# A change to a kernel

A Trainium2 kernel in raw Bass. Each change is traced through the code before it is run; then its result is given, and at the end why.

## The inputs

From the reference program:

~~~python
D_MODEL = 1024
BATCH = 1
SEQ = 512
DEPTH = 2
SSM_GROUP = 16
N_GROUPS = D_MODEL // SSM_GROUP
SSM_STATE = 64
N_HEADS = 16
HEAD_DIM = D_MODEL // N_HEADS
ATTN_DIM = N_HEADS * HEAD_DIM
D_FF = 4 * D_MODEL
Q_BLOCK = 128
N_A_LAYERS = DEPTH // 2
N_B_LAYERS = DEPTH - N_A_LAYERS
RMS_EPS = 1e-6
DT_MIN = 1e-3
DT_MAX = 1e-1
DEPTH_2 = 1
MEM_LEN = 256
DIFF_HEADS = 8
DIFF_HEAD_DIM = 64
DIFF_V_DIM = 2 * DIFF_HEAD_DIM
DIFF_QK_WIDTH = DIFF_HEADS * 2 * DIFF_HEAD_DIM
DIFF_WIDTH = DIFF_HEADS * DIFF_V_DIM
CONV_WIDTH = D_MODEL
CONV_K = 3
MEM_HEADS = 4
MEM_HEAD_DIM = 256
MEM_WIDTH = MEM_HEADS * MEM_HEAD_DIM
N_BRANCH = 3
D_FF_2 = 4 * D_MODEL
NORM_EPS = 1e-6
MASK_VALUE = -1e30
SPLIT_SIZES = (DIFF_QK_WIDTH, DIFF_QK_WIDTH, DIFF_WIDTH, 3 * CONV_WIDTH, MEM_WIDTH, N_BRANCH * D_MODEL)
SPLIT_POINTS = tuple(int(v) for v in np.cumsum(SPLIT_SIZES)[:-1])
PROJ_WIDTH = int(sum(SPLIT_SIZES))
_drawn_inputs = setup_inputs
def setup_inputs(seed=0):
    out = dict(first_inputs(seed))
    for name, value in second_inputs(seed + 1).items():
        if name != "x":
            out[name + "_2"] = value
    return out
def setup_inputs(seed=0):
    import zlib
    import numpy as np
    out = dict(_drawn_inputs(seed))
    spreads = {}
    factors = {'ssm_a_re': 64.0,
     'norm_mem_g_2': 8.0,
     'q_norm_g_2': 6.577,
     'k_norm_g_2': 6.163,
     'lam_k1_2': 2.997,
     'lam_q2_2': 24.141,
     'lam_k2_2': 64.0,
     'subln_g_2': 11.855,
     'mq_norm_g_2': 8.0,
     'mk_norm_g_2': 8.0,
     'norm_mlp_g_2': 3.802}
    for name, (base, spread) in spreads.items():
        noise = np.random.default_rng([zlib.crc32(name.encode()), seed]).standard_normal(out[name].shape)
        drawn = base * np.exp(spread * noise) if base else spread * noise
        out[name] = __import__('jax').numpy.asarray(drawn.astype(out[name].dtype))
    for name, factor in factors.items():
        out[name] = (out[name] * factor).astype(out[name].dtype)
    return out
~~~

## The kernel

This version passes the check below. Parts that the changes do not touch are left out, as marked.

~~~python
import math
from contextlib import ExitStack
import numpy as np
import concourse.bass as bass
from concourse import mybir
F32 = mybir.dt.float32
F32R = mybir.dt.float32r
ACT = mybir.ActivationFunctionType
ALU = mybir.AluOpType
AX = mybir.AxisListType
P = 128
D = 1024
L = 512
KC = D // P
TB = L // P
# ... lines 16 to 35 left out
STAGES = [("glu", 16)]
# ... lines 37 to 44 left out
FIRST, COUNT, NSLAB = {}, dict(STAGES), 0
for _n, _c in STAGES:
    FIRST[_n] = NSLAB
    NSLAB += _c
RAW = 4
MEM_SLABS, MEM_PAIRS, MEM_ROWS = 16, 8, 4
VECS = ["mlp0", "mix1", "kv", "mlp1", "final", "mix_2", "memg", "mlp_2", "cw0", "cw1", "cw2", "bg0", "bg1", "bg2"]
COLS = ["bf", "qg", "kg", "sub", "mq0", "mq1", "mk0", "mk1", "sgn"]
# ... lines 53 to 55 left out
class Slab:
    def __init__(self, at, idx, it, body):
        self.at, self.idx, self.it, self.body = at, idx, it, body
    def done(self, d=0):
        n = self.at + d + 1
        return n if self.it is None else self.it * self.body + n
    def raw_full(self, d=0):
        n = 16 * ((self.at + d) // RAW + 1)
        return n if self.it is None else self.it * (16 * self.body // RAW) + n
# ... lines 65 to 70 stand in the diff
    def up(self, sem, by=1):
        self.n[sem] = self.n.get(sem, 0) + by
        return self.now(sem)
    def now(self, sem, d=0):
        n = self.n.get(sem, 0) + d
        return n if self.it is None or not self.per.get(sem) else self.it * self.per[sem] + n
def loop(eng, cnt, times, per):
    before = {s: cnt.n.get(s, 0) for s in per}
    with eng.Fori(0, times) as it:
        cnt.it, cnt.per = it, per
        yield it
        cnt.it, cnt.per = None, {}
# ... lines 83 to 85 left out
def slabs(eng, cnt, name, per, body=4, peel=0):
    first, count = FIRST[name], COUNT[name]
# ... lines 88 to 99 left out
def two_blocks(nc, a):
    ctx = ExitStack()
    base = 16512
    KB = 1024
    def at(name, off, shape, dt=F32):
        return nc.alloc_sbuf_tensor_at(name, [P] + list(shape), dt, offset=base + off)
# ... lines 106 to 111 left out
    XH, XL = at("x_hi", P1 * KB, [KC, L], F32R), at("x_lo", (P1 + 16) * KB, [KC, L], F32R)
    AH, AL = at("a_hi", P2 * KB, [KC, L], F32R), at("a_lo", (P2 + 16) * KB, [KC, L], F32R)
    QH, QL = at("q_hi", P3 * KB, [KC, L], F32R), at("q_lo", (P3 + 16) * KB, [KC, L], F32R)
    KH, KL = at("k_hi", P4 * KB, [KC, L], F32R), at("k_lo", (P4 + 16) * KB, [KC, L], F32R)
    VH2, VL2 = at("v2_hi", P2 * KB, [TB, D], F32R), at("v2_lo", (P2 + 16) * KB, [TB, D], F32R)
    NE = TB * (TB + 1) // 2 * P
# ... lines 118 to 127 left out
    D_E = [at(f"dif_e{i}", (48 + 5 * i) * KB, [NE]) for i in range(2)]
# ... lines 129 to 145 left out
    S = ss("ssm_s", G * NK * 4, [G, NK])
# ... lines 147 to 181 left out
    RB = sm("rms", [L])
    T, T2, SQ, ACC, PSQ = (sm(n, [L]) for n in ("t", "t2", "sq", "acc", "psq"))
    VAL = at("val", (P2 + 28) * KB, [L])
    ident = sm("ident", [P])
    onesr, bo64 = sm("ones", [P], F32R), sm("ones64", [P], F32R)
# ... lines 187 to 193 stand in the diff
    vec = {n: VECT[:, i, :] for i, n in enumerate(VECS)}
    col = {n: COLT[:, i:i + 1] for i, n in enumerate(COLS)}
    lamv = at("lam_v", (P4 + 31) * KB, [4 * HD])
    mx, sums, rs = sm("mx", [2, TB]), sm("sums", [2, TB]), sm("rs", [2, TB])
    lam2, nlam, epsc = sm("lam2", [2]), sm("nlam", [1]), sm("epsc", [len(PERS) + 1])
    vec["final_mix"] = sm("final_mix", [KC])[:]
    MBUF = (T, VAL, at("val2", (P2 + 24) * KB, [L]), at("val3", (P2 + 30) * KB, [L]))
# ... lines 201 to 213 left out
    with ctx:
        LIN = [pb("lin0"), pb("lin1")]
# ... lines 216 to 219 left out
        TRP = ctx.enter_context(nc.psum_tensor("tr", [P, 2 * 512], F32))
        TR = [TRP[:, 0:512], TRP[:, 512:1024], pb("tr2")]
        AUX = TR[2]
# ... lines 223 to 237 left out
        s_used, s_evac = sem("slab_used"), sem("slab_evac")
        s_x, s_hid = sem("x_ready"), sem("hid_ready")
        s_t, s_h = sem("t_ready"), sem("h_ready")
# ... lines 241 to 243 left out
        s_ss, s_ms, s_v, s_rt = sem("sumsq_ready"), sem("meansq_ready"), sem("var_ready"), sem("root_ready")
        s_sig, s_sq, s_tp = sem("sig_ready"), sem("square_ready"), sem("transposed")
        s_const = sem("consts_ready")
        s_sqh = sem("square_hi")
# ... lines 248 to 251 left out
        s_ph, s_pl, s_o, s_oh = sem("probs_hi"), sem("probs_lo"), sem("attn_out"), sem("attn_hi")
# ... lines 253 to 279 left out
        def _(sp):
# ... lines 281 to 320 left out
            def z_load(h):
                sp.wait_ge(s_zd[h], 16 * CH)
                sp.dma_start(ZB[:, h * KC // ZP:(h + 1) * KC // ZP, :],
                             a["z"][h * D // ZP:(h + 1) * D // ZP].rearrange("(n p) t -> p n t", p=P)).then_inc(s_zb[h], 16)
# ... lines 325 to 340 left out
            def forget_rows(pair, par):
# ... lines 342 to 347 left out
                for r, (dst, src) in enumerate(((FQB, FPH), (FQB, FPL), (FKB, FNH), (FKB, FNL))):
                    sp.dma_start(dst[f + r:f + r + 1, par, :].bitcast(F32), src[h:h + 1, :].bitcast(F32)).then_inc(s_frow[par], 16)
            qkv0 = FIRST["fox_qkv"]
            first, last = (qkv0 + 6) // RAW * RAW, -(-(qkv0 + 30) // RAW) * RAW
# ... lines 352 to 367 left out
        def _(pe):
            c = Counts()
            def linear(sl, xh, xl, cols=L, mid=None, ready=None, mid_at=3):
                b = (sl.at) % 2
                pe.wait_ge(s_lo, sl.done())
                if sl.at >= 2:
                    pe.wait_ge(s_evac, sl.done(-2))
                out = LIN[b][:, 0:cols]
# ... lines 376 to 382 stand in the diff
                    nc.tensor.matmul(out, WH[:, b, w], xl[:, k, 0:cols], start=False, stop=False)
                    last = nc.tensor.matmul(out, WL[:, b, w], xh[:, k, 0:cols], start=False, stop=(k == KC - 1))
                last.then_inc(s_used, 1)
            def mean_square(cols=L, wait=True):
                pe.wait_ge(s_ss, c.up(s_ss))
                nc.tensor.matmul(AUX[:, 0:cols], onesd, ACC[:, 0:cols], start=True, stop=True).then_inc(s_ms, 1)
            def chunks(n=KC, per=1):
                x0 = c.now(s_x)
                c.up(s_x, n)
                return lambda k: x0 + per * (k + 1)
            def stage(name, xh, xl, cols=L, ready=None, norm=False, mid=None, mid_at=3):
                first = ready is not None
                second = None
                for sl in slabs(pe, c, name, {}, peel=int(first)):
# ... lines 397 to 401 left out
                    first = False
            mem_at = [0]
            def memory(n):
                for i in range(mem_at[0], mem_at[0] + n):
                    slab, k = divmod(i, KC)
                    pair, half = divmod(slab, 2)
                    bank = MB_OF[pair]
                    if k == 0:
                        pe.wait_ge(s_mw[slab % RAW], 16 * (slab // RAW + 1))
# ... lines 411 to 468 left out
            def within(b):
                pe.wait_ge(s_mt[b % 2], 16 * CH * (b // 2 + 1))
                if WB[b] in MB_OF:
                    pe.wait_ge(s_mread, max(p for p in range(MEM_PAIRS - 1) if MB_OF[p] is WB[b]) + 1)
# ... lines 473 to 505 left out
            def glu_part(sl, chunks_of):
# ... lines 507 to 513 left out
                if chunks_of[-1] == KC - 1:
                    last.then_inc(s_used, 1)
# ... lines 516 to 523 left out
            def mlp(name):
                ready = chunks()
                hid0 = c.now(s_hid)
                buf = [(AH, AL), (QH, QL)]
                for part in ("up0", "up1", "down0", "up2", "down1", "up3", "down2", "down3"):
                    q = int(part[-1])
                    if part[:-1] == "up":
                        stage(f"{name}.{part}", XH, XL, L, ready, True)
                        ready = None
# ... lines 533 to 537 left out
            def to_keys(name, xh, xl, cols=L, blocks=TB, first=None, behind=None):
                def turn(t, x_seen):
                    pe.wait_ge(s_x, x_seen)
                    for b in range(blocks):
                        last = nc.tensor.transpose(TR[0][:, b * P:(b + 1) * P], t[:, b * P:(b + 1) * P], ident[:])
                    last.then_inc(s_tp, 1)
                before = None
                for sl in slabs(pe, c, name, {s_x: 4}, peel=1):
# ... lines 546 to 552 stand in the diff
                    c.up(s_x)
                def last_turn():
                    pe.wait_ge(s_evac, FIRST[name] + COUNT[name])
                    turn(T2, c.now(s_x, -1))
                return last_turn
            stage("fox_f", AH, AL, L, chunks(2 * KC, 2))
# ... lines 559 to 580 left out
            def causal_values(out, vh, vl, ph, pl, cols):
                for kb in range(TB):
# ... lines 583 to 585 left out
                    dst = out[:, kb * P:L]
# ... lines 587 to 619 left out
            def fox_o_part(sl, chunks_of):
# ... lines 621 to 630 left out
                if chunks_of[-1] == KC - 1:
                    last.then_inc(s_used, 1)
# ... lines 633 to 669 left out
            for i in range(2, COUNT["fox_o"]):
                linear(Slab(FIRST["fox_o"] + i, i, None, 0), QH, QL)
            mlp("mlp2")
            def final_mean_squares():
                pe.wait_ge(s_xcomb, 1)
                nc.tensor.matmul(AUX[:], onesd, SQ[:], start=True, stop=True).then_inc(s_ms, 1)
                nc.tensor.matmul(TR[1][:], onesd, ACC[:], start=True, stop=True).then_inc(s_ms, 1)
            def square_sums(out, ones, hi, start=True, stop=True):
# ... lines 678 to 697 stand in the diff
                    for i, qb in enumerate(bank):
                        n, q = (qb + 1) * P, slice(qb * P, (qb + 1) * P)
                        nc.tensor.matmul(CS[qb], QH[rows, h, q], KH[rows, h, 0:n], start=(i == 0), stop=False)
                        nc.tensor.matmul(CS[qb], QH[rows, h, q], KL[rows, h, 0:n], start=False, stop=False)
                        nc.tensor.matmul(CS[qb], QL[rows, h, q], KH[rows, h, 0:n], start=False, stop=False)
# ... lines 703 to 705 left out
                    last.then_inc(s_sc, 1)
            dif_x0 = c.now(s_x)
            def first_scores():
                pe.wait_ge(s_x, dif_x0 + 2 * KC + 1)
                dif_scores(0, 0)
# ... lines 711 to 718 stand in the diff
                square_sums(AUX, onesr, HSQH)
            for h in range(DH):
                linear(Slab(FIRST["conv"] + 3 * h, 3 * h, None, 0), XH, XL, mid=head_mean_square if h else tail, mid_at=2 if h else 3)
                linear(Slab(FIRST["conv"] + 3 * h + 1, 3 * h + 1, None, 0), XH, XL)
                if h == 0:
                    pe.wait_ge(s_x, c.now(s_x))
                causal_transposes(D_E[0])
# ... lines 726 to 766 left out
            def mem_scores(h):
                for qb in range(TB):
                    q = slice(qb * P, (qb + 1) * P)
                    for j in range(2):
                        ch = 2 * h + j
                        nc.tensor.matmul(MS[qb], KH[:, ch, q], MKH[:, ch, :], start=(j == 0), stop=False)
                        nc.tensor.matmul(MS[qb], KH[:, ch, q], MKL[:, ch, :], start=False, stop=False)
                        last = nc.tensor.matmul(MS[qb], KL[:, ch, q], MKH[:, ch, :], start=False, stop=(j == 1))
# ... lines 775 to 787 stand in the diff
                if h + 1 < MH:
                    pe.wait_ge(s_x, mem_x0 + 2 * (h + 2))
                    mem_scores(h + 1)
                for qb in range(TB):
                    pe.wait_ge(s_p, c.up(s_p))
                    for kb in range(MB):
                        last = nc.tensor.transpose(TR[kb][:, qb * P:(qb + 1) * P], M_E[:, qb, kb * P:(kb + 1) * P], ident[:])
# ... lines 795 to 812 left out
        def _(act):
            c = Counts()
            def split_hi(sl):
                if sl.at + 2 >= NSLAB: return
                b, r = (sl.at + 2) % 2, (sl.at + 2) % RAW
                act.wait_ge(s_raw[r], sl.raw_full(2))
                if sl.at >= 0:
                    act.wait_ge(s_used, sl.done())
                nc.scalar.activation(WH[:, b, :], raw[:, r, :], ACT.Copy).then_inc(s_hi, 1)
            def f32(ap):
                return ap.bitcast(F32)
            def hi(dst, src, scale=1.0):
                nc.scalar.activation(dst, src, ACT.Copy, scale=scale).then_inc(s_h, 1)
            def root(y, ms, per=D, ready=s_ms):
                act.wait_ge(ready, c.up(ready))
                i = PERS.index(per) if per else len(PERS)
                nc.scalar.activation(y, ms, ACT.Abs_reciprocal_sqrt, bias=epsc[:, i:i + 1]).then_inc(s_rt, 1)
                c.up(s_rt)
            def root_and_half_square(y, ms, t, per):
                root(y, ms, per)
                act.wait_ge(s_rt, c.now(s_rt))
                nc.scalar.activation(t, y, ACT.Square, scale=0.5 ** 0.5).then_inc(s_rt, 1)
                c.up(s_rt)
            act.dma_start(T2[:, 0:5 * G], a["ssm_s"]).then_inc(s_in[0], 16)
# ... lines 837 to 840 left out
            for dst, name in ((Cre, "c_re"), (Cim, "c_im")):
                act.dma_start(dst[:], a[name]).then_inc(s_in[4], 16)
# ... lines 843 to 846 left out
            for h in range(2):
                g = slice(h * G // 2, (h + 1) * G // 2)
                nc.scalar.activation(USQ[:, g, :], U[:, g, :], ACT.Square).then_inc(s_usq, 1)
            def mem_read(p):
# ... lines 851 to 855 left out
                nc.scalar.activation(mem_stage[p], MB_OF[p][:], ACT.Copy).then_inc(s_mread, 1)
            top, bot = slice(0, NS), slice(NS, P)
            act.wait_ge(s_pow, 1)
            for first, x, y in ((0, XT, YT), (1, XTP, YTP)):
                if first:
                    act.wait_ge(s_in[2], 16)
                    act.wait_ge(s_me, 16)
                    for k in range(KC):
                        nc.scalar.activation(ME[:, k, :], ME[:, k, :], ACT.Copy, scale=vec["memg"][:, k:k + 1]).then_inc(s_mex, 1)
                j = slice(first, first + CH)
                nc.scalar.activation(x[top], LR[top, j, :], ACT.Copy).then_inc(s_xt, 1)
                nc.scalar.activation(x[bot], LI[bot, j, :], ACT.Copy).then_inc(s_xt, 1)
                nc.scalar.activation(y[top], LI[top, j, :], ACT.Copy, scale=-1.0).then_inc(s_xt, 1)
                nc.scalar.activation(y[bot], LR[bot, j, :], ACT.Copy).then_inc(s_xt, 1)
# ... lines 870 to 941 left out
            def mlp(name, next_gain, squares=False):
                buf = (AH, QH)
# ... lines 944 to 962 left out
            def keys(name, dst, blocks=TB, behind=None):
                for sl in slabs(act, c, name, {s_tp: 4}, peel=int(behind is not None)):
                    split_hi(sl)
                    if behind is not None and sl.idx == 0:
                        behind()
                    act.wait_ge(s_tp, c.up(s_tp))
                    hi(dst[:, 0:blocks, bass.ds(sl.chunk() * P, P)], TR[0][:, 0:blocks * P].rearrange("p (b d) -> p b d", b=blocks))
# ... lines 970 to 975 left out
            def fox_q_hi(j):
                act.wait_ge(s_evac, fox_slab(j).done())
                for par in range(2):
                    hi(FQB[HALF[par], par, :], T[HALF[par], :])
                    nc.scalar.activation(FQA[HALF[par], par, :], T[HALF[par], :], ACT.Copy).then_inc(s_dup, 1)
            def fox_k_hi(j):
                act.wait_ge(s_evac, fox_slab(j).done())
                for par in range(2):
                    hi(FKA[HALF[par], par, :], T[HALF[par], :])
                    nc.scalar.activation(FKA[HALF[1 - par], par, :], T[HALF[par], :], ACT.Copy).then_inc(s_dup, 1)
# ... lines 986 to 993 left out
            def causal_exps(E, comp=0):
                for bank in BANKS:
                    act.wait_ge(s_mx, c.up(s_mx))
                    for qb in bank:
                        nc.scalar.activation(E[:, E_OFF[qb]:E_OFF[qb] + (qb + 1) * P], CS[qb], ACT.Exp, bias=mx[:, comp, qb:qb + 1],
                                             accum_out=sums[:, comp, qb:qb + 1]).then_inc(s_e, 1)
            def causal_hi(dst):
                act.wait_ge(s_tp, c.up(s_tp))
                for bank, n in ((0, L), (1, L), (2, 2 * P)):
                    nc.scalar.activation(dst[:, bank * L:bank * L + n], TR[bank][:, 0:n], ACT.Copy).then_inc(s_ph, 1)
            FOLD = (SQ, PSQ)
            def fox_fold(par):
                act.wait_ge(s_o, c.up(s_o))
                nc.scalar.activation(FOLD[par][0:HD, :], TR[0][HD:P, :], ACT.Copy).then_inc(s_fold, 1)
            def fox_out(par, ch):
                act.wait_ge(s_sum, 2 * ch + par + 1)
                nc.scalar.activation(QH[HALF[par], ch, :], ACC[HALF[par], :], ACT.Copy).then_inc(s_oh, 1)
# ... lines 1011 to 1040 left out
            def residual_hi(name, g):
                for sl in slabs(act, c, name, {}):
                    split_hi(sl)
                    act.wait_ge(s_evac, sl.done())
                    hi(row(XH, sl.chunk()), row(R, sl.chunk()), gain(g, sl.chunk()))
            act.wait_ge(s_v, c.up(s_v))
            nc.scalar.activation(lam2[:], lam2[:], ACT.Exp).then_inc(s_rt, 1)
            c.up(s_rt)
            residual_hi("fox_o", "mlp1")
            act.wait_ge(s_gfm, 1)
            mlp("mlp2", (("final_mix", XH),), True)
# ... lines 1052 to 1082 stand in the diff
            for h in range(DH):
                conv = [Slab(FIRST["conv"] + 3 * h + i, 3 * h + i, None, 0) for i in range(3)]
                if h:
                    causal_exps(D_E[1], 1)
                    root_and_half_square(ACC[:], AUX[:], T2[:], 2 * HD)
                    dif_out(h - 1)
                split_hi(conv[0])
                split_hi(conv[1])
                causal_hi(D_PH)
                if h + 1 < DH:
                    causal_exps(D_E[0], 0)
                split_hi(conv[2])
# ... lines 1095 to 1103 stand in the diff
                if i == 0:
                    act.wait_ge(s_evac, FIRST["conv"] + COUNT["conv"])
                    act.wait_ge(s_o, c.now(s_o))
                    act.wait_ge(s_mst, 16 * MEM_PAIRS)
                    act.dma_start(MX[:], a["mem"]).then_inc(s_memin, 16)
# ... lines 1109 to 1114 left out
            def mixed(name, b):
                for sl in slabs(act, c, name, {s_mg: 2}, peel=1):
                    split_hi(sl)
                    if sl.idx % 2 == 0:
                        act.wait_ge(s_evac, sl.done())
                        nc.scalar.activation(SQ[:], T[:], ACT.Sigmoid, bias=gain(b, sl.chunk(2))).then_inc(s_sig, 1)
# ... lines 1121 to 1130 left out
            def conv_out():
                act.wait_ge(s_krt, 1)
                for sl in slabs(act, c, "conv_o", {s_mg: 2, s_kt: 1, s_km: 1, s_kn: 1}):
                    split_hi(sl)
                    h = sl.chunk(4)
                    if sl.idx % 2 == 0:
                        act.wait_ge(s_evac, sl.done())
                        nc.scalar.activation(SQ[:], T[:], ACT.Sigmoid, bias=gain("bg1", sl.chunk(2))).then_inc(s_sig, 1)
                    else:
                        c.up(s_mg)
                    if sl.idx % 4 == 0:
                        act.wait_ge(s_kt, c.up(s_kt))
                        nc.scalar.activation(KSQ[:], heads(KR, h), ACT.Square).then_inc(s_ksq, 1)
                    if sl.idx % 4 == 1:
                        for mb in range(MB):
                            v = bass.ds(h * 2 * P, 2 * P) if not isinstance(h, int) else slice(2 * h * P, 2 * (h + 1) * P)
                            nc.scalar.activation(MVH[:, mb, v], VR[:, mb, v], ACT.Copy, scale=KEYR[:, mb:mb + 1]).then_inc(s_vhi, 1)
                    if sl.idx % 4 == 2:
                        act.wait_ge(s_km, c.up(s_km))
                        nc.scalar.activation(KACC[:], AUX[:, 0:ML], ACT.Abs_reciprocal_sqrt, bias=epsc[:, 1:2]).then_inc(s_kroot, 1)
                    if sl.idx % 4 == 3:
                        act.wait_ge(s_kn, c.up(s_kn))
                        nc.scalar.activation(heads(MKH, h), heads(KR, h), ACT.Copy).then_inc(s_khi, 1)
            conv_out()
            def mem_exps():
                for qb in range(TB):
                    if qb % 2 == 0:
# ... lines 1158 to 1164 stand in the diff
                for kb in range(MB):
                    nc.scalar.activation(M_PH[:, kb, :], TR[kb][:], ACT.Copy).then_inc(s_ph, 1)
                if h + 1 < MH:
                    mem_exps()
                split_hi(Slab(FIRST["mem_g"] + 2 * h + 1, 2 * h + 1, None, 0))
                for j in range(2):
                    act.wait_ge(s_o, c.up(s_o))
                    nc.scalar.activation(KH[:, 2 * h + j, :], MO[j][:], ACT.Copy).then_inc(s_oh, 1)
            act.wait_ge(s_evac, FIRST["mem_g"] + COUNT["mem_g"])
# ... lines 1174 to 1182 left out
        def _(dve):
            c = Counts()
            TT, STT, TS = nc.vector.tensor_tensor, nc.vector.scalar_tensor_tensor, nc.vector.tensor_scalar
# ... lines 1186 to 1190 left out
            def split_lo(sl):
                if sl.at + 2 >= NSLAB: return
                b, r = (sl.at + 2) % 2, (sl.at + 2) % RAW
                dve.wait_ge(s_hi, sl.done(2))
                TT(WL[:, b, :], raw[:, r, :], f32(WH[:, b, :]), ALU.subtract).then_inc(s_lo, 1)
            def lo(dst, src, h, ready, scale=1.0):
                dve.wait_ge(s_h, c.up(s_h))
                STT(out=dst, in0=src, scalar=scale, in1=f32(h), op0=ALU.mult, op1=ALU.subtract).then_inc(ready, 1)
                c.up(ready)
# ... lines 1200 to 1204 left out
            def split_read():
                dve.wait_ge(s_x, c.now(s_x))
# ... lines 1207 to 1213 left out
            def minus_inv_rms(y, ms, cols, per):
                t = T2[:, 0:cols]
                dve.wait_ge(s_rt, c.up(s_rt, 2))
                after(STT(out=t, in0=ms, scalar=EPS * per / D, in1=t, op0=ALU.add, op1=ALU.mult))
                after(STT(out=y, in0=t, scalar=-1.5, in1=y, op0=ALU.add, op1=ALU.mult))
# ... lines 1219 to 1363 left out
            def mlp(name, next_gain):
                hid = ((AH, AL), (QH, QL))
                for part in ("up0", "up1", "down0", "up2", "down1", "up3", "down2", "down3"):
# ... lines 1367 to 1369 left out
                    for sl in slabs(dve, c, f"{name}.{part}", {s_t: 4, s_h: 4, s_hid: 4} if up else {s_h: 4 * len(next_gain), s_x: 4 * len(next_gain)} if last else {}, peel=int(part == "up0")):
                        dve.wait_ge(s_used, sl.done())
                        n = sl.chunk()
                        if up:
                            first = part == "up0" and sl.idx == 0
# ... lines 1375 to 1395 left out
            def keys(name, rb, h, l, cols=L, blocks=TB, behind=None):
                for sl in slabs(dve, c, name, {s_h: 4, s_x: 4}, peel=int(behind is not None)):
                    dve.wait_ge(s_used, sl.done())
                    TT((T, T2)[sl.idx % 2][:, 0:cols], LIN[sl.at % 2][:, 0:cols], rb, ALU.mult).then_inc(s_evac, 1)
                    split_lo(sl)
                    if behind is not None and sl.idx == 0:
                        behind()
                    s = bass.ds(sl.chunk() * P, P)
                    lo(l[:, 0:blocks, s], TR[0][:, 0:cols].rearrange("p (b d) -> p b d", b=blocks), h[:, 0:blocks, s], s_x)
# ... lines 1405 to 1453 left out
            def causal_max(comp=0):
# ... lines 1455 to 1459 left out
            def causal_lo(h, l):
                for bank, n in ((0, L), (1, L), (2, 2 * P)):
                    dve.wait_ge(s_ph, c.up(s_ph))
                    s = slice(bank * L, bank * L + n)
                    TT(l[:, s], TR[bank][:, 0:n], f32(h[:, s]), ALU.subtract).then_inc(s_pl, 1)
# ... lines 1465 to 1471 left out
            def fox_sum(par):
                dve.wait_ge(s_fold, c.up(s_fold))
                dve.wait_ge(s_x, c.now(s_x))
                TT(ACC[HALF[par], :], TR[0][0:HD, :], FOLD[par][0:HD, :], ALU.add).then_inc(s_sum, 1)
            def fox_out(par, ch):
                dve.wait_ge(s_oh, c.up(s_oh))
                TT(QL[HALF[par], ch, :], ACC[HALF[par], :], f32(QH[HALF[par], ch, :]), ALU.subtract).then_inc(s_x, 1)
# ... lines 1479 to 1511 left out
            def residual(name, g):
                for sl in slabs(dve, c, name, {s_h: 4, s_x: 4}):
                    n = sl.chunk()
                    dve.wait_ge(s_used, sl.done())
                    TT(row(R, n), row(R, n), LIN[sl.at % 2][:], ALU.add).then_inc(s_evac, 1)
# ... lines 1517 to 1538 left out
            dve.wait_ge(s_gfm, 1)
            mlp("mlp2", (("final_mix", XH, XL),))
            dve.wait_ge(s_xsum, 1)
            STT(out=SQ[:], in0=ACC[:], scalar=EPS, in1=PSQ[:], op0=ALU.mult, op1=ALU.add).then_inc(s_xcomb, 1)
            split_lo(Slab(FIRST["dif_q"], 0, None, 0))
            inv_root(RB[:], AUX[:], T2[:], EPS * EPS)
# ... lines 1545 to 1579 stand in the diff
                refine(PSQ[:], TR[1][:], ACC[:], EPS)
            keys("dif_v", RB[:], VH2, VL2, behind=behind_first_values)
            def dif_probs():
                dve.wait_ge(s_e, c.up(s_e, 2 * TB))
                after(nc.vector.reciprocal(rs[:], sums[:]))
                after(TS(rs[:, 1, :], rs[:, 1, :], nlam[:], None, ALU.mult))
# ... lines 1586 to 1590 left out
            def dif_norm():
                minus_inv_rms(ACC[:], AUX[:], L, 2 * HD)
                dve.wait_ge(s_oh, c.up(s_oh))
                STT(out=T[:], in0=T[:], scalar=col["sub"], in1=ACC[:], op0=ALU.mult, op1=ALU.mult).then_inc(s_t, 1)
# ... lines 1595 to 1597 left out
            for h in range(DH):
# ... lines 1599 to 1604 left out
                dve.wait_ge(s_used, conv[0].done())
                TT(u, LIN[conv[0].at % 2][:], RB[:], ALU.mult).then_inc(s_evac, 1)
# ... lines 1607 to 1609 left out
                dve.wait_ge(s_used, conv[1].done())
                dve.wait_ge(s_evac, conv[0].done())
                TT(u, LIN[conv[1].at % 2][:], u, ALU.mult).then_inc(s_evac, 1)
# ... lines 1613 to 1621 left out
                dve.wait_ge(s_used, conv[2].done())
                TT(y, LIN[conv[2].at % 2][:], y, ALU.mult).then_inc(s_evac, 1)
                split_lo(conv[2])
                dve.wait_ge(s_evac, conv[2].done())
                TT(y, y, RB[:], ALU.mult).then_inc(s_t, 1)
# ... lines 1627 to 1630 left out
            def mixed(name, first=False):
                per = {s_sig: 2, s_mg: 2}
                for sl in slabs(dve, c, name, per):
                    dve.wait_ge(s_used, sl.done())
                    if sl.idx % 2 == 0:
                        split_read()
                        TT(T[:], LIN[sl.at % 2][:], RB[:], ALU.mult).then_inc(s_evac, 1)
# ... lines 1638 to 1641 left out
                    if first:
                        TT(row(M, n), LIN[sl.at % 2][:], SQ[:], ALU.mult).then_inc(s_evac, 1)
# ... lines 1644 to 1647 left out
                    TT(T2[:], LIN[sl.at % 2][:], SQ[:], ALU.mult).then_inc(s_evac, 1)
                    split_lo(sl)
                    dve.wait_ge(s_evac, sl.done())
                    TT(row(M, n), row(M, n), T2[:], ALU.add).then_inc(s_mg, 1)
# ... lines 1652 to 1660 left out
            def conv_out():
                for sl in slabs(dve, c, "conv_o", {s_sig: 2, s_mg: 2, s_kroot: 1, s_khi: 1, s_vhi: 2, s_step: 3}):
                    dve.wait_ge(s_used, sl.done())
                    h, n = sl.chunk(4), sl.chunk(2)
                    if sl.idx % 2 == 0:
                        split_read()
                        TT(T[:], LIN[sl.at % 2][:], RB[:], ALU.mult).then_inc(s_evac, 1)
                    else:
                        dve.wait_ge(s_sig, c.up(s_sig))
                        TT(T2[:], LIN[sl.at % 2][:], SQ[:], ALU.mult).then_inc(s_evac, 1)
                    split_lo(sl)
                    if sl.idx % 2:
                        dve.wait_ge(s_evac, sl.done())
                        TT(row(M, n), row(M, n), T2[:], ALU.add).then_inc(s_mg, 1)
# ... lines 1675 to 1677 left out
                    if sl.idx % 4 == 1:
                        for mb in range(MB):
                            v = bass.ds(h * 2 * P, 2 * P) if not isinstance(h, int) else slice(2 * h * P, 2 * (h + 1) * P)
                            dve.wait_ge(s_vhi, c.up(s_vhi))
                            STT(out=MVL[:, mb, v], in0=VR[:, mb, v], scalar=KEYR[:, mb:mb + 1], in1=f32(MVH[:, mb, v]),
                                op0=ALU.mult, op1=ALU.subtract).then_inc(s_mkv, 1)
# ... lines 1684 to 1692 left out
                    if sl.idx % 4 == 3:
                        dve.wait_ge(s_khi, c.up(s_khi))
                        TT(heads(MKL, h), heads(KR, h), f32(heads(MKH, h)), ALU.subtract).then_inc(s_mkv, 2)
            conv_out()
            def mem_max():
# ... lines 1698 to 1703 left out
            def mem_gate(i):
                sl = Slab(FIRST["mem_g"] + i, i, None, 0)
                dve.wait_ge(s_used, sl.done())
                TT(MG[i][:], LIN[sl.at % 2][:], RB[:], ALU.mult).then_inc(s_evac, 1)
                split_lo(sl)
            def mem_probs():
                dve.wait_ge(s_e, c.up(s_e, TB))
# ... lines 1711 to 1717 stand in the diff
                mem_gate(2 * h)
                if h + 1 < MH:
                    mem_max()
                for kb in range(MB):
                    dve.wait_ge(s_ph, c.up(s_ph))
                    i = TT(M_PL[:, kb, :], TR[kb][:], f32(M_PH[:, kb, :]), ALU.subtract)
                i.then_inc(s_pl, 1)
                mem_gate(2 * h + 1)
                for j in range(2):
                    dve.wait_ge(s_oh, c.up(s_oh))
                    TT(KL[:, 2 * h + j, :], MO[j][:], f32(KH[:, 2 * h + j, :]), ALU.subtract).then_inc(s_x, 1)
                    c.up(s_x)
            for n in range(KC):
                sl = Slab(FIRST["mem_o"] + n, n, None, 0)
                dve.wait_ge(s_used, sl.done())
# ... lines 1733 to 1735 left out
                TT(T2[:], LIN[sl.at % 2][:], MG[n][:], ALU.mult).then_inc(s_evac, 1)
                split_lo(sl)
                dve.wait_ge(s_evac, sl.done())
                TT(M[:, n, :], M[:, n, :], T2[:], ALU.add).then_inc(s_mg, 1)
# ... lines 1740 to 1746 left out
        def _(pool):
            c = Counts()
            g_ = nc.gpsimd
# ... lines 1750 to 1783 left out
            def lag_zero(b):
                pool.wait_ge(s_kp, 2 * (b + 1))
                lag0 = KP[0:GC, b % 2, :, CH - 1, :]
                g_.tensor_tensor(lag0, lag0, DK[0:GC, b * GB:(b + 1) * GB, :], ALU.add).then_inc(s_kd, 1)
# ... lines 1788 to 1790 left out
            for b in range(BATCHES):
# ... lines 1792 to 1802 left out
                g_.tensor_tensor(clb, clb, TC[:], ALU.add).then_inc(s_cl, 1)
# ... lines 1804 to 1811 left out
            for n in range(KC):
                pool.wait_ge(s_t, c.up(s_t))
                square_sum(R[:, n, :], n)
            pool.sem_inc(s_ss, 1)
            def residual_squares(stage):
                for n in range(KC):
                    pool.wait_ge(s_evac, FIRST[stage] + n + 1)
# ... lines 1819 to 1822 left out
            for par in range(2):
                for t in (FQB, FKB):
                    after(g_.memset(t[FROW[par]:FROW[par] + 4, par, :].bitcast(F32), 1.0))
            pool.sem_inc(s_pad, 1)
            residual_squares("mlp1.down3")
            residual_squares("fox_o")
            for n in range(1, KC):
                pool.wait_ge(s_xq, 2 * (n + 1))
                for total, squares in ((PSQ, XQG), (ACC, XQ)):
                    after(g_.tensor_tensor(total[:], squares[:, 0, :] if n == 1 else total[:], squares[:, n, :], ALU.add))
# ... lines 1833 to 1840 stand in the diff
            pool.wait_ge(s_memin, 16)
            for n in range(KC):
                square_sum(MX[:, n, :], n, ML, MSQ)
            pool.sem_inc(s_ss, 1)
            for n in range(COUNT["mem_q"]):
                square_lo(SQH)
            residual_squares("merge_o")
TWO_PI = (6.28125, float(np.float32(0.0019350051879882812)), float(np.float32(2 * math.pi - 6.28125 - 0.0019350051879882812)))
def kernel(**inputs):
# ... lines 1850 to 1858 left out
        up, down = cols(w1), [cols(w2[q * D:(q + 1) * D]) for q in range(QUARTERS)]
# ... lines 1860 to 1883 left out
    def col(v):
# ... lines 1885 to 1919 left out
~~~

## The check

Each version is built for the chip and then run in the instruction-level simulator with its race detector on. The run must end, and the outputs must be finite and agree with the reference within bounds. A version can fail by a data race, a semaphore race, a deadlock, NaN or inf, wrong values, a read of memory that it has not written, or a refusal by the build. The simulator fills memory that was never written with NaN and refuses most reads of bytes that still belong to an earlier tile.

## Change 1, to the kernel above

~~~diff
--- before.py
+++ after.py
@@ -65,6 +65,9 @@
     def chunk(self, per=1):
         n = self.idx // per
         return n if self.it is None else self.it * (self.body // per) + n
+QK = 16
+def mean_at(i):
+    return max(KC * (i + 1) + KC - 1, 2 * KC + KC - 1 + 7 * i)
 class Counts:
     def __init__(self):
         self.n, self.it, self.per = {}, None, {}
@@ -187,7 +190,7 @@
     onesd = onesr[:].bitcast(F32)
     ones_build = RB[:, P:3 * P].rearrange("p (i n) -> p i n", i=2)
     bo16 = PSQ[:, 0:P]
-    SQL = at("sq_lo", 198 * KB, [L], F32R)[:]
+    SQL = at("sq_lo", 198 * KB, [L], F32R)
     SQH, HSQH = at("sq_hi", (P2 + 4) * KB, [L], F32R), at("head_sq_hi", 58 * KB, [L], F32R)
     maskr, identr = sm("mask_r", [P], F32R), sm("ident_r", [P], F32R)
     VECT, COLT = sm("vecs", [len(VECS), KC]), sm("cols", [len(COLS)])
@@ -376,7 +379,10 @@
                 for k in range(KC):
                     if ready is not None:
                         pe.wait_ge(s_x, ready(k))
-                    if k == mid_at and mid is not None:
+                    if isinstance(mid, dict):
+                        if k in mid:
+                            mid[k]()
+                    elif k == mid_at and mid is not None:
                         mid()
                     w = slice(k * P, (k + 1) * P)
                     nc.tensor.matmul(out, WH[:, b, w], xh[:, k, 0:cols], start=(k == 0), stop=False)
@@ -546,7 +552,7 @@
                     def mid():
                         pe.wait_ge(s_evac, sl.done(-1))
                         turn((T, T2)[(sl.idx + 1) % 2], c.now(s_x, -1))
-                    linear(sl, xh, xl, cols, mid if before else first, mid_at=3 if before else 5)
+                    linear(sl, xh, xl, cols, mid if before else first)
                     if behind is not None and before is None:
                         behind()
                     before = sl
@@ -678,20 +684,26 @@
                 pe.wait_ge(s_sqh, c.up(s_sqh, 2))
                 nc.tensor.matmul(out[:], ones[:], hi[:], start=start, stop=False)
                 pe.wait_ge(s_sq, c.up(s_sq))
-                nc.tensor.matmul(out[:], ones[:], SQL, start=False, stop=stop).then_inc(s_ms, 1)
-            def head_norm(name, ones, xh, xl, group=1, ready=None, first=None, before_last=None):
-                def means(i):
-                    out = AUX if i != 1 or ready is None else TR[0]
-                    square_sums(out, ones, SQH, i % group == 0, i % group == group - 1)
-                for i in range(COUNT[name]):
-                    late = i == 1 and ready is not None
-                    mid = first if i == 0 else final_mean_squares if late else (lambda: means(i - 1))
-                    if before_last is not None and i == COUNT[name] - 1:
+                nc.tensor.matmul(out[:], ones[:], SQL[:], start=False, stop=stop).then_inc(s_ms, 1)
+            def qk_mean(i):
+                return lambda: square_sums((AUX, TR[0])[i % 2], bo64, SQH)
+            def query_keys(ready, before_last):
+                for n in range(QK):
+                    mids = {mean_at(i) % KC: qk_mean(i) for i in range(QK) if mean_at(i) // KC == n}
+                    if n == 1:
+                        mids[3] = final_mean_squares
+                    if n == QK - 1:
                         before_last()
-                    linear(Slab(FIRST[name] + i, i, None, 0), xh, xl, mid=mid, ready=None if i else ready, mid_at=3 if late else 5)
-                    if late:
-                        means(0)
-                return lambda: means(COUNT[name] - 1)
+                    linear(Slab(FIRST["dif_q"] + n, n, None, 0), XH, XL, mid=mids, ready=None if n else ready)
+                return {mean_at(QK - 1) % KC: qk_mean(QK - 1)}
+            def mem_queries(before_last):
+                def mean(i):
+                    return {KC - 1: lambda: square_sums((AUX, TR[0])[i // 2 % 2], onesr, SQH, i % 2 == 0, i % 2 == 1)}
+                for n in range(KC):
+                    if n == KC - 1:
+                        before_last()
+                    linear(Slab(FIRST["mem_q"] + n, n, None, 0), XH, XL, mid=mean(n - 1) if n else None)
+                return mean(KC - 1)
             def dif_scores(h, comp):
                 rows = slice(HD * comp, HD * comp + HD)
                 for bank in BANKS:
@@ -711,8 +723,7 @@
             def second_scores():
                 pe.wait_ge(s_e, c.up(s_e, TB))
                 dif_scores(0, 1)
-            tail = head_norm("dif_q", bo64, XH, XL, ready=chunks())
-            tail = head_norm("dif_k", bo64, XH, XL, first=tail, before_last=first_scores)
+            tail = query_keys(chunks(), first_scores)
             c.up(s_x, 2 * KC)
             tail = to_keys("dif_v", XH, XL, first=tail, behind=second_scores)
             def head_mean_square():
@@ -775,13 +786,13 @@
                     if qb % 2:
                         last.then_inc(s_sc, 1)
             def mem_gate(i, mid=None):
-                linear(Slab(FIRST["mem_g"] + i, i, None, 0), XH, XL, mid=mid, mid_at=5)
+                linear(Slab(FIRST["mem_g"] + i, i, None, 0), XH, XL, mid=mid)
             mem_x0 = c.now(s_x)
             def first_mem_scores():
                 pe.wait_ge(s_x, mem_x0 + 2)
                 pe.wait_ge(s_mkv, 4 * MH)
                 mem_scores(0)
-            tail = head_norm("mem_q", onesr, XH, XL, 2, before_last=first_mem_scores)
+            tail = mem_queries(first_mem_scores)
             for h in range(MH):
                 mem_gate(2 * h, tail if h == 0 else None)
                 pe.wait_ge(s_e, c.up(s_e, TB))
@@ -1052,31 +1063,53 @@
             split_hi(Slab(FIRST["dif_q"], 0, None, 0))
             root(RB[:], AUX[:], None)
             root(PSQ[:], TR[1][:])
-            def head_norm(name, dst, bufs, cols=L, group=1, per=D, before_last=None, pair_first=False):
-                def his(first):
-                    for i in range(first, first + group):
+            def squares(src):
+                nc.scalar.activation(SQH[:], src[:], ACT.Square).then_inc(s_sqh, 1)
+                nc.scalar.activation(SQ[:], src[:], ACT.Square).then_inc(s_sqh, 1)
+            def qk_root(i):
+                root_and_half_square(ACC[:], (AUX, TR[0])[i % 2][:], T2[:], D)
+            def qk_hi(i):
+                act.wait_ge(s_t, c.up(s_t))
+                hi((QH if i < KC else KH)[:, i % KC, :], MBUF[i % 4][:])
+            def query_keys(before_last):
+                for n in range(1, QK):
+                    if n == QK - 1:
+                        before_last()
+                    means = [i for i in range(QK) if mean_at(i) // KC == n]
+                    for i in means:
+                        qk_root(i)
+                        if i == means[-1]:
+                            split_hi(Slab(FIRST["dif_q"] + n, n, None, 0))
+                        act.wait_ge(s_evac, FIRST["dif_q"] + i + 2)
+                        squares(MBUF[(i + 1) % 4])
+                        qk_hi(i)
+                    if n == 1:
+                        split_hi(Slab(FIRST["dif_q"] + n, n, None, 0))
+                        act.wait_ge(s_evac, FIRST["dif_q"] + 1)
+                        squares(MBUF[0])
+                qk_root(QK - 1)
+                qk_hi(QK - 1)
+            query_keys(lambda: causal_exps(D_E[0], 0))
+            keys("dif_v", VH2, behind=lambda: causal_exps(D_E[1], 1))
+            def mem_queries(before_last):
+                def group_his(g):
+                    for i in range(2 * g, 2 * g + 2):
                         act.wait_ge(s_t, c.up(s_t))
-                        hi(dst[:, i, :], bufs[i % len(bufs)][:, 0:cols])
-                for i in range(COUNT[name]):
-                    sl = Slab(FIRST[name] + i, i, None, 0)
-                    if before_last is not None and i == COUNT[name] - 1:
+                        hi(KH[:, i, :], MBUF[i % 4][:])
+                for n in range(KC):
+                    if n == KC - 1:
                         before_last()
-                    act.wait_ge(s_evac, sl.done())
-                    nc.scalar.activation(SQH[:], bufs[i % len(bufs)][:], ACT.Square).then_inc(s_sqh, 1)
-                    nc.scalar.activation(SQ[:], bufs[i % len(bufs)][:], ACT.Square).then_inc(s_sqh, 1)
-                    if i and i % group == 0:
-                        his(i - group)
-                    if sl.at != FIRST["dif_q"]:
-                        split_hi(sl)
-                    if i % group == group - 1:
-                        ms = TR[0] if pair_first and i == 1 else AUX
-                        root_and_half_square(ACC[:, 0:cols], ms[:, 0:cols], T2[:, 0:cols], per)
-                    else:
+                    if n % 2:
                         act.wait_ge(s_ms, c.up(s_ms))
-                his(COUNT[name] - group)
-            head_norm("dif_q", QH, (T, VAL), pair_first=True)
-            head_norm("dif_k", KH, (T, VAL), before_last=lambda: causal_exps(D_E[0], 0))
-            keys("dif_v", VH2, behind=lambda: causal_exps(D_E[1], 1))
+                    elif n:
+                        root_and_half_square(ACC[:], (AUX, TR[0])[(n // 2 - 1) % 2][:], T2[:], 2 * P)
+                    split_hi(Slab(FIRST["mem_q"] + n, n, None, 0))
+                    act.wait_ge(s_evac, FIRST["mem_q"] + n + 1)
+                    squares(MBUF[n % 4])
+                    if n and n % 2 == 0:
+                        group_his(n // 2 - 1)
+                root_and_half_square(ACC[:], TR[0][:], T2[:], 2 * P)
+                group_his(KC // 2 - 1)
             def dif_out(n):
                 act.wait_ge(s_t, c.up(s_t))
                 hi(QH[:, n, :], T[:])
@@ -1095,9 +1128,9 @@
                 act.wait_ge(s_t, c.up(s_t))
                 hi(KH[:, h, :], CY[:, h, :])
                 act.wait_ge(s_o, c.up(s_o))
+                nc.scalar.activation(T[:], TR[0][:], ACT.Copy).then_inc(s_oh, 1)
                 nc.scalar.activation(HSQH[:], TR[0][:], ACT.Square).then_inc(s_sqh, 1)
                 nc.scalar.activation(SQ[:], TR[0][:], ACT.Square).then_inc(s_sqh, 1)
-                nc.scalar.activation(T[:], TR[0][:], ACT.Copy).then_inc(s_oh, 1)
             root_and_half_square(ACC[:], AUX[:], T2[:], 2 * HD)
             dif_out(DH - 1)
             def memory_in(i):
@@ -1158,7 +1191,7 @@
                         act.wait_ge(s_mx, c.up(s_mx))
                     nc.scalar.activation(M_E[:, qb, :], MS[qb], ACT.Exp,
                                          bias=mx[:, 0, qb:qb + 1], accum_out=sums[:, 0, qb:qb + 1]).then_inc(s_e, 1)
-            head_norm("mem_q", KH, MBUF, L, 2, 2 * P, mem_exps)
+            mem_queries(mem_exps)
             for h in range(MH):
                 split_hi(Slab(FIRST["mem_g"] + 2 * h, 2 * h, None, 0))
                 act.wait_ge(s_tp, c.up(s_tp))
@@ -1545,35 +1578,40 @@
             resid_root = c.up(s_rt)
             def norm_resid(n):
                 STT(out=R[:, n, :], in0=R[:, n, :], scalar=gain("final", n), in1=PSQ[:], op0=ALU.mult, op1=ALU.mult).then_inc(s_rnorm, 1)
-            def head_norm(name, rb, gs, h, l, bufs, cols=L, group=1, per=D, before_last=None, in_last=None, pair_first=False):
-                def los(first):
-                    for i in range(first, first + group):
-                        lo(l[:, i, :], bufs[i % len(bufs)][:, 0:cols], h[:, i, :], s_x)
-                for i in range(COUNT[name]):
-                    sl = Slab(FIRST[name] + i, i, None, 0)
-                    if before_last is not None and i == COUNT[name] - 1:
+            def query_evac(slab, buf):
+                dve.wait_ge(s_used, slab + 1)
+                split_read()
+                TT(buf[:], LIN[slab % 2][:], RB[:], ALU.mult).then_inc(s_evac, 1)
+            def query_norm(ms, bufs, gains, per, slab):
+                minus_inv_rms(ACC[:], ms[:], L, per)
+                dve.wait_ge(s_evac, slab + 1)
+                for b, g in zip(bufs, gains):
+                    STT(out=b[:], in0=b[:], scalar=col[g], in1=ACC[:], op0=ALU.mult, op1=ALU.mult).then_inc(s_t, 1)
+                    c.up(s_t)
+            def query_keys(before_last):
+                first = FIRST["dif_q"]
+                def qk_norm(i):
+                    query_norm((AUX, TR[0])[i % 2], [MBUF[i % 4]], ["qg" if i < KC else "kg"], D, first + i)
+                def qk_lo(i):
+                    h, l = (QH, QL) if i < KC else (KH, KL)
+                    lo(l[:, i % KC, :], MBUF[i % 4][:], h[:, i % KC, :], s_x)
+                for n in range(1, QK):
+                    if n == QK - 1:
                         before_last()
-                    for n in range(2 * i if pair_first and i < 2 else i, 2 if pair_first and i == 0 else i + 1):
-                        dve.wait_ge(s_used, FIRST[name] + n + 1)
-                        split_read()
-                        TT(bufs[n % len(bufs)][:, 0:cols], LIN[(FIRST[name] + n) % 2][:, 0:cols], rb, ALU.mult).then_inc(s_evac, 1)
-                    if i and i % group == 0:
-                        los(i - group)
-                    if sl.at != FIRST["dif_q"]:
-                        split_lo(sl)
-                    if i % group < group - 1:
-                        continue
-                    if in_last is not None and i == COUNT[name] - 1:
-                        in_last()
-                    minus_inv_rms(ACC[:, 0:cols], (TR[0] if pair_first and i == 1 else AUX)[:, 0:cols], cols, per)
-                    dve.wait_ge(s_evac, sl.done())
-                    for j in range(group):
-                        s = bufs[(i - group + 1 + j) % len(bufs)][:, 0:cols]
-                        STT(out=s, in0=s, scalar=col[gs[j]], in1=ACC[:, 0:cols], op0=ALU.mult, op1=ALU.mult).then_inc(s_t, 1)
-                        c.up(s_t)
-                los(COUNT[name] - group)
-            head_norm("dif_q", RB[:], ["qg"], QH, QL, (T, VAL), pair_first=True)
-            head_norm("dif_k", RB[:], ["kg"], KH, KL, (T, VAL), before_last=causal_max)
+                    if n == 1:
+                        query_evac(first, MBUF[0])
+                    query_evac(first + n, MBUF[n % 4])
+                    means = [i for i in range(QK) if mean_at(i) // KC == n]
+                    for i in means:
+                        qk_norm(i)
+                        if i == means[0]:
+                            split_lo(Slab(first + n, n, None, 0))
+                        qk_lo(i)
+                    if n == 1:
+                        split_lo(Slab(first + n, n, None, 0))
+                qk_norm(QK - 1)
+                qk_lo(QK - 1)
+            query_keys(causal_max)
             def behind_first_values():
                 causal_max(1)
                 dve.wait_ge(s_rt, resid_root)
@@ -1711,7 +1749,26 @@
                 after(nc.vector.reciprocal(rs[:, 0, :], sums[:, 0, :]))
                 for qb in range(TB):
                     TS(M_E[:, qb, :], M_E[:, qb, :], rs[:, 0, qb:qb + 1], None, ALU.mult).then_inc(s_p, 1)
-            head_norm("mem_q", RB[:], ["mq0", "mq1"], KH, KL, MBUF, L, 2, 2 * P, mem_max, mem_probs)
+            def mem_queries(before_last, after_last):
+                first = FIRST["mem_q"]
+                def group_norm(g):
+                    query_norm((AUX, TR[0])[g % 2], [MBUF[2 * g % 4], MBUF[2 * g % 4 + 1]], ["mq0", "mq1"], 2 * P, first + 2 * g + 1)
+                def group_los(g):
+                    for i in range(2 * g, 2 * g + 2):
+                        lo(KL[:, i, :], MBUF[i % 4][:], KH[:, i, :], s_x)
+                for n in range(KC):
+                    if n == KC - 1:
+                        before_last()
+                    query_evac(first + n, MBUF[n % 4])
+                    if n and n % 2 == 0:
+                        group_norm(n // 2 - 1)
+                    split_lo(Slab(first + n, n, None, 0))
+                    if n and n % 2 == 0:
+                        group_los(n // 2 - 1)
+                after_last()
+                group_norm(KC // 2 - 1)
+                group_los(KC // 2 - 1)
+            mem_queries(mem_max, mem_probs)
             for h in range(MH):
                 if h:
                     mem_probs()
@@ -1833,8 +1890,8 @@
             pool.sem_inc(s_xsum, 1)
             def square_lo(hi):
                 pool.wait_ge(s_sqh, c.up(s_sqh, 2))
-                g_.tensor_tensor(SQL, SQ[:], hi[:].bitcast(F32), ALU.subtract).then_inc(s_sq, 1)
-            for n in range(COUNT["dif_q"] + COUNT["dif_k"]):
+                g_.tensor_tensor(SQL[:], SQ[:], hi[:].bitcast(F32), ALU.subtract).then_inc(s_sq, 1)
+            for n in range(QK):
                 square_lo(SQH)
             for h in range(DH):
                 square_lo(HSQH)
~~~

### Trace

1. Hunks in order.
 - Constants: `QK`, `mean_at`.
 - `SQL` becomes a tensor handle; its printed users gain `[:]`.
 - `linear`: `mid` may be a dict keyed by k.
 - `to_keys`: the first mid loses k=5.
 - PE: `query_keys` sends means alternately to AUX (TR[2]) and TR[0]; `mem_queries` alternates per pair.
 - `mem_gate`: `mid_at` dropped.
 - ACT: matching `query_keys` and `mem_queries`; in the conv loop the Copy into T moves ahead of the two squares.
 - DVE: `query_evac`, `query_norm`, both drivers; four buffers MBUF (T, VAL, val2, val3).
 - Pool: 16 `square_lo`.

2. `mean_at` by hand: i=0 gives 23 (slab 2, k7), 1 gives 30 (slab 3, k6), 2 gives 37 (4, k5), 6 gives 65 (8, k1), 7 gives 72 (9, k0), 8 gives 79 (9, k7), 9 gives 87 (10, k7), 14 gives 127 (15, k7), 15 gives 135 (16, k7). Slab 1 holds no mean, only `mids[3] = final_mean_squares`. Slab 9 holds two. The returned dict {7: mean 15} reaches dif_v slab 0 through `first`. No key collides.

3. Counts. ACT squares: one in n=1, then i+1 for i=0..14, so 16; Pool has 16 and PE has 16. `s_ms` gets one per mean and `qk_root` takes one each. `s_x`: `dif_x0` plus 8 from `chunks()`, plus 8 query lows, plus the low of key 0 equals `dif_x0 + 2 * KC + 1`; that low comes in DVE's n=9, before PE's slab 15. They agree.

4. Does slab 9 hang? PE k7 needs squares(8). ACT, in n=9 with i=7, does `qk_root(7)`, waits `s_evac` FIRST+9 (slab 8, evacuated in DVE's n=8), then squares(8), and only then `qk_hi(7)`. So mean 8 runs, slab 9 ends, DVE evacuates it and does `qk_norm(7)`. DVE's `split_lo(9)` waits `split_hi(9)`, which ACT issues after `qk_hi(7)` and `qk_root(8)`; `s_t` for 7 precedes `split_lo`. It proceeds.

5. Start and end of that stage. n=1: DVE evacuates slabs 0 and 1; ACT `split_hi(1)` needs slab 1 used, and slab 1 holds only the final means. Slab 2 k7 needs squares(0), which needs FIRST+1. n=15: squares(15) waits FIRST+16, given by `query_evac` after slab 15, whose mean 14 was already fed. PE then meets mean 15 in dif_v. No cycle.

6. Reuse in the q/k stage. MBUF slot n%4 is rewritten at slab n; the low of n-4 was issued in iteration n-2 or n-3, and `split_read` waits its `s_x`. Mean i+2 writes the bank of mean i: it needs squares(i+2), issued after `qk_hi(i)`, which waited `s_t` of i, after DVE's read of that bank. SQH, SQ and SQL are rewritten after `s_ms` of the last mean. ACC and T2 are rewritten by `qk_root(i+1)` after `qk_hi(i)`. These are ordered.

7. TR[0] after mean 15: `turn` in dif_v slab 1 writes TR[0]. It waits `s_evac` of dif_v slab 0, whose TT DVE issues after `qk_norm(15)` and `qk_lo(15)`; the low waits `s_h`, which waits `s_t`. Both the DVE and the ACT reads of TR[0] lie behind it. val3 and val2 lie inside VL2, written by `lo` in `keys` only after those lows. Closed.

8. Conv order: s_oh now comes before the squares that still read TR[0]. `head_mean_square` sits in the next head's first slab, before `causal_transposes`; its body is left out in part, but `c.up(s_sqh, 2)` in `square_sums` covers both squares. The path after the last head is not printed in full; left there.

9. mem_q on PE: mean i runs in slab i+1 at k7, with bank `(AUX, TR[0])[i // 2 % 2]`: 0,1 AUX; 2,3 TR[0]; 4,5 AUX; 6,7 TR[0]. Mean 7 runs inside `mem_gate(0, tail)`. ACT takes `s_ms` at odd n and roots at even n; squares(n) follow mean n-1. Group 0 is read in n=2 before mean 4 in slab 5. Those trips are sound.

10. The last pair: who reads TR[0], and who writes it next? ACT reads it in `root_and_half_square(ACC[:], TR[0][:], T2[:], 2 * P)` after mean 7. DVE reads it in `group_norm(3)`, issued after `after_last()`, that is after `mem_probs`. The next writer is PE, h=0: `nc.tensor.transpose(TR[kb][:, qb * P:(qb + 1) * P], M_E[...])` with kb=0, which is TR[0].

11. PE's waits between mean 7 and that transpose: `pe.wait_ge(s_e, c.up(s_e, TB))`, met by `mem_exps`, which ACT ran before its last mem_q slab; `s_x >= mem_x0 + 2 * (h + 2)` = mem_x0+4, met by the lows of groups 0 and 1 in DVE's n=2 and n=4; then `s_p`. The `s_p` increments come from the TS lines of `mem_probs`, which DVE issues before `group_norm(3)`. Could `s_p` still imply the read? No: increments on earlier instructions say nothing about a later one. Nor does any of the three follow ACT's last root, which itself waits for mean 7.

12. Could `mem_scores(1)` carry an order? It is 24 matmuls with no wait in it. The gate slab's own `s_evac` wait is for mem_q slab 6. So nothing orders the transposes into TR[0] behind the ACT root or the two-input DVE op that reads `ms`. The old code kept that pair in AUX, which the transposes (TR[0], TR[1]) never touch. The Trainium skill's PSUM page asks for a semaphore guard by bank and quadrant for exactly such a PE write beside an engine read.

13. Does the rest of mem_q hang? DVE's `mem_probs` needs only `s_e`; `group_norm(3)` needs ACT's root after mean 7, which PE reaches in the gate. No.

14. Weighing: operands, counts and slots hold, and no deadlock shows. The unguarded TR[0] between mem_q's last mean and head 0's transposes is missing its edge on every schedule, so the race detector is expected to report it before any comparison of values.

Verdict before the run: it fails with a data race (chance of passing: 7 in 100).

### Result

The version failed with a data race.

~~~text
PsumBankConflict: PSUM bank conflict (core 0): PE WRITE(tr) and the earlier Activation READ(tr) both use PSUM bank 5, partitions 0-31, and nothing orders them: the earlier instruction is Activation instruction #1040 and engine PE is only synchronized with Activation instructions through #1039.
Prior Instruction I-12457 : ACT Activation wait:S[meansq_ready]>=38 out=[dt.float32@acc_135_set:[[512, 128], [1, 512]]] in=[dt.float32@tr_set:[[1024, 128], [1, 512]], dt.float32@epsc_154_set+1:[[4, 128], [1, 1]], 1, 0] func=ActivationFunctionType.Abs_reciprocal_sqrt  update:S[root_ready]++1
Current Instruction I-7826 :  PE Matmult wait:S[probs_ready]>=97 out=[dt.float32@tr_set:[[1024, 128], [1, 128]]] in=[dt.float32@ident_138_set:[[128, 128], [1, 128]], dt.float32@mem_e_89_set:[[1024, 128], [1, 128]]] start_tensor_calc=True stop_tensor_calc=True is_transpose=True tile_size=(128, 128) tile_position=(0, 0) 
~~~

## Trying a fix

Steps 10 to 12 found it: Activation #1040 is the last mem_q root, waiting `meansq_ready` 38 and reading `tr`, bank 5; PE's transpose waits only `probs_ready` 97. Swapping the banks puts group 3 in AUX, keeps alternation and also covers DVE's unguarded `group_norm(3)` read.

~~~diff
--- before.py
+++ after.py
@@ -699,5 +699,5 @@
             def mem_queries(before_last):
                 def mean(i):
-                    return {KC - 1: lambda: square_sums((AUX, TR[0])[i // 2 % 2], onesr, SQH, i % 2 == 0, i % 2 == 1)}
+                    return {KC - 1: lambda: square_sums((TR[0], AUX)[i // 2 % 2], onesr, SQH, i % 2 == 0, i % 2 == 1)}
                 for n in range(KC):
                     if n == KC - 1:
@@ -1103,5 +1103,5 @@
                         act.wait_ge(s_ms, c.up(s_ms))
                     elif n:
-                        root_and_half_square(ACC[:], (AUX, TR[0])[(n // 2 - 1) % 2][:], T2[:], 2 * P)
+                        root_and_half_square(ACC[:], (TR[0], AUX)[(n // 2 - 1) % 2][:], T2[:], 2 * P)
                     split_hi(Slab(FIRST["mem_q"] + n, n, None, 0))
                     act.wait_ge(s_evac, FIRST["mem_q"] + n + 1)
@@ -1109,5 +1109,5 @@
                     if n and n % 2 == 0:
                         group_his(n // 2 - 1)
-                root_and_half_square(ACC[:], TR[0][:], T2[:], 2 * P)
+                root_and_half_square(ACC[:], AUX[:], T2[:], 2 * P)
                 group_his(KC // 2 - 1)
             def dif_out(n):
@@ -1753,5 +1753,5 @@
                 first = FIRST["mem_q"]
                 def group_norm(g):
-                    query_norm((AUX, TR[0])[g % 2], [MBUF[2 * g % 4], MBUF[2 * g % 4 + 1]], ["mq0", "mq1"], 2 * P, first + 2 * g + 1)
+                    query_norm((TR[0], AUX)[g % 2], [MBUF[2 * g % 4], MBUF[2 * g % 4 + 1]], ["mq0", "mq1"], 2 * P, first + 2 * g + 1)
                 def group_los(g):
                     for i in range(2 * g, 2 * g + 2):
~~~

Groups 0 and 2 now use TR[0]. Group 2's reads precede the `s_t` that `group_his(2)` awaits before `squares(7)`'s successor, the last root; DVE reads them before `mem_probs`, whose `s_p` PE awaits. ACT's group 2 root precedes `squares(6)`, which PE awaits through `s_sqh`. Group 0 reaches TR[0] earlier, but only after `squares(0)`, behind older ACT and DVE reads. No count changes. A fault hidden in the left-out memory lines is the remaining risk. Chance of passing: 85 in 100.

The patched version passed the check.

The run confirms the bank swap in the simulator; the patched version was not run on a chip. It cures the fault for both readers, adds no wait and keeps the alternation. Which write to `AUX` follows group 3 stands in left-out lines, and the try does not name it; in the kernel before the change that pair lay in `AUX` too. No hunk was run alone.

## Why change 1 failed

The rule, from the message and the Trainium skill's PSUM page, is that two engines on one bank and quadrant need an order. Before the change `mem_q` kept every mean in `AUX`, which head 0's transposes do not write. The page says colliding accesses raise an error and readers mostly get wrong data, so a chip run could end so if the two overlapped in time.

The trace in hindsight. The verdict before the run was right. Steps 10 to 12 decided it, by naming the next writer of `TR[0]` and testing each PE wait against the last ACT and DVE reads. Recounted: `mean_at` gives 23, 65, 72, 79, 127 and 135; the stage has 16 squares; key 0 makes `dif_x0 + 17`; `mem_scores(1)` has 24 matmuls without a wait. Step 8 is false where it says that the body of `head_mean_square` is left out in part: the body is the one printed line `square_sums(AUX, onesr, HSQH)`. The path after the last head is left out, as that step says, and step 12's "mem_q slab 6" assumes that `mem_g` follows `mem_q` in the left-out stage list. The patched version keeps the conv reorder, so its pass settles the path after the last head for the simulator. The result names the ACT read only; that the DVE read was unguarded too rests on the trace.

To carry over. When a change moves accumulation results between PSUM banks, find the next access to each bank it now uses, also in the following stage, and check that the waits which that engine has passed by then, one or several together, are met only after every other engine's earlier accesses to the bank.
